# A change to a kernel

A Trainium2 kernel in raw Bass. Each change is traced through the code before it is run; then its result is given, and at the end why.

## The inputs

From the reference program:

~~~python
D_MODEL = 1024
BATCH = 1
SEQ = 128
DEPTH = 2
DEC_BATCH = 1
DEC_SEQ = 512
PAST_LEN = 128
GRID_W = 64
HEAD_DIM = 64
N_BRANCH = 4
BRANCH_DIM = D_MODEL // N_BRANCH
NA_HEADS = BRANCH_DIM // HEAD_DIM
NA_WIN_H = 8
NA_WIN_W = 16
NA_QCOLS = 16
NA_KCOLS = 32
SWA_Q_HEADS = BRANCH_DIM // HEAD_DIM
SWA_KV_HEADS = 2
SWA_WINDOW = 128
SWA_BLOCK = 128
FNET_GROUPS = 4
FNET_GROUP_DIM = BRANCH_DIM // FNET_GROUPS
DIFF_HEADS = 4
DIFF_V_DIM = BRANCH_DIM // DIFF_HEADS
DIFF_QK_DIM = DIFF_V_DIM // 2
D_FF = ((-(-8 * D_MODEL // 3)) + 255) // 256 * 256
Q_BLOCK = 128
ROPE_BASE = 10000.0
NORM_EPS = 1e-6
NEG_INF = -1e30
NA_W = NA_HEADS * HEAD_DIM
SWA_QW = SWA_Q_HEADS * HEAD_DIM
SWA_KW = SWA_KV_HEADS * HEAD_DIM
FNET_W = FNET_GROUPS * FNET_GROUP_DIM
DIFF_QKW = DIFF_HEADS * 2 * DIFF_QK_DIM
DIFF_VW = DIFF_HEADS * DIFF_V_DIM
SPLIT_SIZES = (NA_W, NA_W, NA_W, SWA_QW, SWA_KW, SWA_KW, FNET_W, DIFF_QKW, DIFF_QKW, DIFF_VW)
kernel_name = "hybrid_flow_prefix_step"
~~~

The reference program's inputs, by name, type and shape:

~~~text
x_prompt: float32 [1, 128, 1024]
x_sample: float32 [1, 512, 1024]
cache_na_kv: float32 [1, 2, 2, 128, 4, 64]
cache_swa_kv: float32 [1, 2, 2, 128, 2, 64]
cache_diff_kv: float32 [1, 2, 2, 128, 4, 64]
c: float32 [1, 1024]
c_ctx: float32 [1024]
norm1_g: float32 [2, 1024]
norm2_g: float32 [2, 1024]
ada_w: float32 [2, 1024, 6144]
ada_b: float32 [2, 6144]
w_in: float32 [2, 1024, 2304]
na_rpb: float32 [2, 4, 15, 31]
swa_sink: float32 [2, 4]
diff_lambda: float32 [2, 4, 32]
diff_subln_g: float32 [2, 64]
w_branch: float32 [2, 4, 256, 1024]
w_gate: float32 [2, 1024, 4096]
b_gate: float32 [2, 4096]
w_o: float32 [2, 1024, 1024]
w_ffn_in: float32 [2, 1024, 5632]
w_ffn_out: float32 [2, 2816, 1024]
final_norm_g: float32 [1024]
~~~

## The kernel

This version passes the check below. Parts that the changes do not touch are left out, as marked.

~~~python
from contextlib import ExitStack
import math
import numpy as np
import concourse.bass as bass
from concourse import mybir
F32 = mybir.dt.float32
F32R = mybir.dt.float32r
ALU = mybir.AluOpType
ACT = mybir.ActivationFunctionType
AX = mybir.AxisListType
P = 128
DM = 1024
KD = DM // P
NCTX, NLAT = 128, 512
T = NCTX + NLAT
TH = T // 2
TILES = T // P
L = 2
DFF = 2816
HD = 64
GRID_W = 64
PAST = 128
KEYS = NLAT + PAST
EPS = 1e-6
SC_HEAD = HD ** -0.5
LOWEST = -3.0e38
SC_DIFF = 32 ** -0.5
NA_Q, SWA_Q, DIFF_Q, NA_K, DIFF_K, SWA_K = 0, 2, 4, 6, 8, 10
IN_A, IN_B = 10, 8
QK = IN_A + 1
V_NA, V_SWA, V_DIFF = 0, 256, 384
NBR = 4
# ... lines 33 to 49 left out
NS = NLAT // 2 + 1
PAIRS = [("na", t, c) for t in (None, 0, 1, 2, 3) for c in range(2)] + \
        [("swa", t, c) for t in (None, 0, 1, 2, 3) for c in range(2)] + \
        [("df", t, h) for t in (None, 0, 1, 2, 3) for h in range(4)]
NP = len(PAIRS)
F_OF = [sum(1 if k == "df" else 2 for k, _, _ in PAIRS[:p]) for p in range(NP + 1)]
NF = F_OF[NP]
# ... lines 57 to 59 left out
def step_order():
    first = NBR * KD - KD
    jobs = [[(n, k) for k in range(STEPS)] for n in range(N_GATE)]
    order = [step for n in range(first) for step in jobs[n]]
    order += jobs[first][:KD] + jobs[first + 1][:KD] + jobs[first][KD:] + jobs[first + 1][KD:]
    return order + [step for n in range(first + 2, N_GATE) for step in jobs[n]]
# ... lines 66 to 75 left out
        kind, t, _ = PAIRS[p]
# ... lines 77 to 105 left out
C_ID, C_ONE, C_RS, C_RD, C_CB, C_SB, C_C1, C_S1, NCC = [i * P for i in range(9)]
def build(nc, xT, ada, adb, win, wgu, wo, wff, wfa, wfb, vec, cond, fgv, cst, rope, dft, bias, ckT, cvt,
          yT, okT, ovt):
    with ExitStack() as ctx:
        def sem(name):
            return ctx.enter_context(nc.semaphore(name))
# ... lines 112 to 118 left out
        TB = 4 * T
# ... lines 120 to 122 left out
        x = at(a_, "x", [P, KD, T])
        rstd, sqacc = at(a_ + KD * TB, "rstd", [P, T]), at(a_ + (KD + 1) * TB, "sqacc", [P, T])
        qk = at(a_, "qk", [P, QK, T])
        H = at(b_, "H", [P, 2, KD, T], F32R)
        adae = at(b_, "adae", [P, 2 * AG_E, 4, KD * P])
        V = at(c_, "V", [P, TILES, 640])
        G = at(c_, "G", [P, 2, FA, T], F32R)
        BR = at(e_, "BR", [P, 2, 4, T], F32R)
        dfs = at(e_, "dfs", [P, 4, 2 * NLAT])
        mg = at(d_, "mg", [P, KD, T])
        xn = mg
        ft, ftp = at(d_, "ft", [P, 2, 2, NLAT]), at(d_ + 16 * NLAT, "ftp", [P, 2, 2, NCTX])
        fs = at(d_, "fs", [P, 2, NS])
        rp = [at(e_ + 2 * TB, "rp0", [P, 2, NLAT]), at(e_ + 6 * TB, "rp1", [P, 2, NLAT])]
# ... lines 137 to 144 left out
        tmp = at(room(4 * TB), "tmp", [P, 4, T])
        wst = at(room(2 * FA * P * 4), "wst", [P, 2, FA * P])
        wr = at(room(4 * FA * P * 4), "wr", [P, 2, 2, FA * P], F32R)
        con = at(room(NCC * 4), "con", [P, NCC])
        cds = at(room(KD * 32 * 4), "cds", [P, KD, 32])
        vc = at(room(NV * 4), "vc", [P, NV])
        cd = at(room(KD * 2 * 4), "cd", [P, KD, 2])
        fg = at(room(KD * 4), "fg", [P, KD])
        mod = at(room(48 * 2 * 4), "mod", [P, 48, 2])
        am = at(room(2 * KD * 2 * 4), "am", [P, 2, KD, 2])
        st = at(room(96 * 4), "st", [P, 96])
        assert where <= 229344, where
        nm, rs, rv = st[:, 0:4], st[:, 4:8], st[:, 64:72]
        lam2, neglam, c1 = st[:, 12:14], st[:, 14:15], st[:, 16:18]
        epst = st[:, 18:19]
        rt = st[:, 72:72 + TILES]
# ... lines 161 to 166 stand in the diff
        def halves(ap):
            return ap.rearrange("p (h t) -> p h t", h=2)
        ld_x, ld_c, ld_v, ld_cd, ld_r, ld_f = [sem(n) for n in ("ld_x", "ld_c", "ld_v", "ld_cd", "ld_r", "ld_f")]
        st_x, ld_d = sem("st_x"), sem("ld_d")
        cond_wide = sem("cond_wide")
        ld_a = [sem(f"ld_a{i}") for i in range(2 * AG_E)]
        ld_m, ld_m2, ada_round = sem("ld_m"), sem("ld_m2"), sem("ada_round")
        grow_out, group_turned = sem("grow_out"), sem("group_turned")
        ld_w = [sem(f"ld_w{i}") for i in range(2)]
        ld_b = [sem(f"ld_b{i}") for i in range(2)]
        ld_ck, ld_cv = sem("ld_ck"), sem("ld_cv")
        st_k, st_y = sem("st_k"), sem("st_y")
        w_hi = [sem(f"w_hi{i}") for i in range(2)]
        w_lo = [sem(f"w_lo{i}") for i in range(2)]
        lin = [sem(f"lin{i}") for i in range(2)]
        drained = [sem(f"drained{i}") for i in range(2)]
        split = sem("split")
        a_hi = sem("a_hi")
        br_hi, br_lo = sem("br_hi"), sem("br_lo")
        norm_x = sem("norm_x")
        h_hi = sem("h_hi")
        a_f = sem("a_f")
        v_f = sem("v_f")
        a_own, v_own = sem("a_own"), sem("v_own")
        sq = sem("sq")
        sqs = sem("sqs")
        nsum = sem("nsum")
        nrt = sem("nrt")
        diag = sem("diag")
        nbc = sem("nbc")
        nrs = sem("nrs")
        cond_ready = sem("cond_ready")
# ... lines 199 to 205 stand in the diff
        bt_done = sem("bt_done")
        fin = sem("fin")
        SPLITS = (KD, KD, KD, FA, FB)
        SP0 = [sum(SPLITS[:i]) for i in range(6)]
        PER_SPL = SP0[5]
        PER_VF = 1 + KD // 2 + KD
        S_H1, S_MG, S_H2, S_GA, S_GB = range(5)
        HI0, PER_HI = {S_MG: 0, S_GA: KD, S_GB: KD + FA}, KD + FA + FB
        PER_BR = 2 * NBR
        N_DF = sum(1 for k, _, _ in PAIRS if k == "df")
        def odd_h(l, k):
            return l * PER_VF + (k + 1) // 2
        def gate0(l):
            return 1 + l * PER_DR + D0[GATE]
        def combs(l, p):
            return l * N_DF + p - (NP - N_DF) + 1
# ... lines 222 to 226 left out
        ident, ones = con[:, C_ID:C_ID + P], con[:, C_ONE:C_ONE + P]
        class Own:
            def __init__(self, eng, s):
                self.eng, self.s, self.n = eng, s, 0
            def mark(self, ins):
                self.n += 1
                ins.then_inc(self.s, 1)
            def wait(self):
                self.eng.wait_ge(self.s, self.n)
            def step(self, ins):
                self.mark(ins)
                self.wait()
        def next_places(p):
            return [n for q in ((p - 1, "b"), (p - 1, "z"), (p, "a"), (p, "x")) for n in ups_in(*q)]
        def turn_at(l, c):
            if l and c == 2:
                return 0
            i = c // 4 - 1
            return groups_in(l)[i] if c % 4 == 0 and 0 <= i < len(groups_in(l)) else None
        def rounds_late(l):
# ... lines 247 to 253 stand in the diff
            for started in (*w_lo, *lin, *drained):
                sy.sem_inc(started, 1)
            sy.dma_start(cd[:], cond).then_inc(ld_cd, 16)
            sy.dma_start(con[:], cst).then_inc(ld_c, 16)
            sy.dma_start(vc[:], vec[0]).then_inc(ld_v, 16)
            sy.dma_start(x[:], xT).then_inc(ld_x, 16)
            def weight(l, stage, src, j, s, skip=0):
                n = l * PER_SLOT + SLOT0[stage] // 2 + j
                sy.wait_ge(w_lo[s], 1 + n)
                sy.dma_start(wst[:, s, 0:UNITS[stage] * P], src[l, 2 * j + s + skip]).then_inc(ld_w[s], 16)
            def job_weight(l, n):
                s = n % 2
                sy.wait_ge(w_lo[s], 1 + l * PER_SLOT + SLOT0[GATE] // 2 + n // 2)
                sy.dma_start(wst[:, s, 0:UNITS[GATE] * P], wgu[l, job(n)[2]]).then_inc(ld_w[s], 16)
            def quad(l, first, r, n):
                sy.wait_ge(ada_round, n)
                sy.dma_start(sm[:], adb[l, bass.ds(first + 4 * r, 4)].rearrange("c p k -> p c k")).then_inc(ld_m, 16)
            def pair_bias(l, p):
# ... lines 272 to 277 left out
                elif kind == "swa" and t is not None and c == 0:
# ... lines 279 to 281 left out
                    sy.dma_start(bt[:, t % 2, NLAT - n * P:NLAT], bias[l, t, 4, :, lo * P:(lo + n) * P]).then_inc(ld_b[t % 2], 16)
                    sy.dma_start(bt[:, t % 2, NLAT:KEYS], bias[l, t, 4, :, NLAT:KEYS]).then_inc(ld_b[t % 2], 16)
# ... lines 284 to 288 left out
            for l in range(L):
                for c in range(2, IN_A + IN_B):
                    weight(l, W_IN, win, c // 2, c % 2)
                    i = (c - 3) // 2
                    if c % 2 and c >= 3 and i < 2 * len(groups_in(l)):
                        rnd = 2 * groups_in(l)[0] + i
                        quad(l, 8 * AG_E, rnd, rounds_late(l) + rnd)
                    if c == 6:
                        sy.wait_ge(lin[0], 1 + l * PER_DR + 1)
                        sy.dma_start(dfs[:], dft.rearrange("c p k -> p c k")).then_inc(ld_d, 16)
                        sy.dma_start(ck[:], ckT[l]).then_inc(ld_ck, 16)
                for n in range(2):
                    job_weight(l, n)
                sy.wait_ge(ada_round, rounds_late(l) + 2 * AG_L - 2)
                sy.dma_start(cv[:], cvt[l]).then_inc(ld_cv, 16)
                pair_bias(l, 2)
                sy.wait_ge(f1, 2 * l + 2)
                for i in range(2):
                    sy.dma_start(rp[i][:], rope[:, 2 * i:2 * i + 2]).then_inc(ld_r, 16)
                for s in range(2):
# ... lines 309 to 314 stand in the diff
                for p in range(NP + 1):
                    if p >= 2 and p + 1 < NP:
                        pair_bias(l, p + 1)
# ... lines 318 to 323 stand in the diff
                    sy.wait_ge(st_x, 16 * KD * l)
                for k in range(KD):
                    if ahead + k < N_GATE:
                        job_weight(l, ahead + k)
                    sy.dma_start(x[:, k, :], (xs if l else xT)[:, k, :]).then_inc(ld_x, 16)
                for s in range(2):
                    weight(l, W_O, wo, 0, s)
                sy.wait_ge(lin[1], gate0(l) + N_GATE)
                for t, ready, rnd in ((sm, ld_m, 2 * AG_L - 2), (smc, ld_m2, 2 * AG_L - 1)):
                    sy.dma_start(t[:], adb[l, 8 * AG_E + 4 * rnd:8 * AG_E + 4 * rnd + 4].rearrange("c p k -> p c k")).then_inc(ready, 16)
                with sy.Fori(1, SLOTS[W_O] // 2) as j:
                    for s in range(2):
                        weight(l, W_O, wo, j, s)
                if l + 1 < L:
                    for s in range(2):
                        weight(l, FF_A, wff, 0, s)
                    sy.wait_ge(drained[0], 1 + l * PER_DR + D0[W_O])
# ... lines 341 to 381 left out
            sy.wait_ge(ld_r, 32 * L)
        @block.tensor
        def _(pe):
            def product(out, w, act, k, first, last):
                for i, (wi, ai) in enumerate(((0, 0), (0, 1), (1, 0))):
# ... lines 387 to 392 left out
            def chunk(l, stage, j, s, act, kk, ready=None, halfway=None):
                pe.wait_ge(drained[s], 1 + l * PER_DR + D0[stage] + j)
                for n, k in enumerate(kk):
# ... lines 396 to 414 left out
            def fill(l, p, place):
                for n, k in FILL.get((p, place), ()):
# ... lines 417 to 424 left out
                    else:
                        if k == KD:
                            pe.wait_ge(drained[1], gate0(l) + n)
                            pe.wait_ge(br_lo, l * PER_BR + 2 * (n // KD) + 2)
# ... lines 429 to 443 left out
            def norm_sum(n):
                pe.wait_ge(ld_c, 16)
                pe.wait_ge(sqs, n)
                for t in range(TILES):
                    mm = pe.matmul(ss[0][:, 0, t:t + 1], sqacc[:, t * P:(t + 1) * P], ones[:, 0:1], start=True, stop=True)
                mm.then_inc(nsum, 1)
            def norm_spread(n):
                for t in range(TILES):
                    pe.wait_ge(diag, n * TILES + t + 1)
                    mm = pe.matmul(sflat[0][:, t * P:(t + 1) * P], ones, rstd[:, t * P:(t + 1) * P], start=True, stop=True)
                mm.then_inc(nbc, 1)
            def unit(p, u):
                kind, t, c = PAIRS[p]
                if kind == "na":
                    return NA_Q + c, NA_K + c, 64 * u, 64, c
                if kind == "swa":
                    return SWA_Q + c, SWA_K, 64 * u, 64, 2
                return DIFF_Q + c // 2, DIFF_K + c // 2, (c % 2) * 64 + 32 * u, 32, 3 + c // 2
            def scores(l, p):
                kind, t, c = PAIRS[p]
                if p == 0:
# ... lines 465 to 472 stand in the diff
                    pe.wait_ge(ld_ck, 16 * (l + 1))
                lo, n = span_of(kind, t)
                q0 = 0 if t is None else NCTX + t * P
                if n:
                    for u in range(2):
                        qc, kc, r, m, _ = unit(p, u)
                        pe.matmul(sflat[u][:, NLAT - n * P:NLAT], qk[r:r + m, qc, q0:q0 + P],
                                  qk[r:r + m, kc, NCTX + lo * P:NCTX + (lo + n) * P], start=True, stop=True)
                if p:
                    pe.wait_ge(o_out, l * NF + F_OF[p])
                for u in range(2):
                    qc, kc, r, m, cc = unit(p, u)
                    pe.matmul(sflat[u][:, NLAT:KEYS], qk[r:r + m, qc, q0:q0 + P],
                              qk[r:r + m, kc, 0:NCTX] if t is None else ck[r:r + m, cc, :], start=True, stop=True)\
                        .then_inc(s_ready, 1)
            def turn_probs(l, p):
                kind, t, c = PAIRS[p]
                _, n = span_of(kind, t)
                for u in range(F_OF[p + 1] - F_OF[p]):
# ... lines 492 to 498 left out
            def values(l, p):
                kind, t, c = PAIRS[p]
                lo, n = span_of(kind, t)
                for u in range(F_OF[p + 1] - F_OF[p]):
                    f = F_OF[p] + u
                    pe.wait_ge(pt_out, l * NF + f + 1)
                    if l * NF + f >= 2:
                        pe.wait_ge(o_out, l * NF + f - 1)
                    if t is not None:
                        pe.wait_ge(ld_cv, 16 * (l + 1))
                    v0 = {"na": V_NA + (2 * c + u) * HD, "swa": V_SWA + u * HD, "df": V_DIFF + c * HD}[kind]
                    for j in range(4 - n, 5):
                        val = V[:, 0, v0:v0 + HD] if t is None else \
                            cv[:, v0:v0 + HD] if j == 4 else V[:, 1 + lo + j - (4 - n), v0:v0 + HD]
                        mm = pe.matmul(sflat[f % 2][:, KEYS:KEYS + HD], pts[:, f % 2, j * P:(j + 1) * P], val,
# ... lines 514 to 525 left out
            for l in range(L):
# ... lines 527 to 536 left out
                else:
                    pe.wait_ge(mods, 2 * l + 1)
                    quad_in(0)
                    modulate(ss[1], sm, 0)
                    norm_sum(l * 2 * KD + KD)
                    quad_in(1)
                    modulate(ss[1], smh, 1)
                    norm_spread(2 * l)
                late = AG_E + l * (AG_E + AG_L)
                for c in range(IN_A + IN_B):
# ... lines 547 to 559 left out
                    if c > IN_A:
# ... lines 561 to 565 left out
                        for t in range(TILES):
                            mm = pe.transpose(sflat[1][:, t * P:(t + 1) * P], tmp[:, 2 + b, t * P:(t + 1) * P], ident)
                        mm.then_inc(turned, 1)
                    if c % 2 and c < 4 * len(groups_in(l)):
                        quad_in(0)
                        modulate(ss[0], sm, c // 2 % 2)
                pe.wait_ge(mod_out, AG_L * (l + 1) - 1)
                pe.wait_ge(ld_d, 16 * (l + 1))
                for c in range(2):
                    pe.wait_ge(v_out, l * NV_TM + NV_TM - 1 + c)
                    for kc in range(4):
                        for i in range(2):
                            pe.matmul(ss[c][:, i, 0:NS], FU[:, 1 + kc, c * P:(c + 1) * P],
                                      dfs[:, kc, i * NLAT:i * NLAT + NS], start=(kc == 0), stop=(kc == 3))
                    for i in range(2):
                        mm = pe.matmul(ss[c][:, i, NLAT - P:NLAT], FU[:, 0, c * P:(c + 1) * P],
                                       con[:, C_C1 + i * P:C_C1 + (i + 1) * P], start=True, stop=True)
                    mm.then_inc(f1, 1)
                for s in range(2):
                    pe.wait_ge(drained[s], gate0(l))
                fill(l, 0, "f")
                pe.wait_ge(f2, 2 * l + 2)
                for c in range(2):
                    for i in range(2):
                        pe.matmul(ss[i][:, c, 0:NS], con[:, C_CB + i * P:C_CB + (i + 1) * P], ft[:, c, i, 0:NS],
                                  start=True, stop=True)
                for c in range(2):
                    for i in range(2):
                        mm = pe.matmul(ss[0][:, c, NLAT - P:NLAT], con[:, C_CB + i * P:C_CB + (i + 1) * P], ftp[:, c, i, :],
                                       start=(i == 0), stop=(i == 1))
                mm.then_inc(f3, 1)
                for p in range(NP + 1):
# ... lines 598 to 608 stand in the diff
                        fill(l, p, "x")
                        pe.wait_ge(br_lo, l * PER_BR + (4 if p == TURN_NA else 6))
                    if p:
                        values(l, p - 1)
                    fill(l, p, "b")
                    if p < NP:
                        scores(l, p)
                    fill(l, p, "z")
                pe.wait_ge(sub_d, l + 1)
                turn_branch(l, NP)
                fill(l, NP, "x")
                fill(l, NP + 1, "a")
                first_pair(l, W_O, S_MG)
                with pe.Fori(1, KD // 2) as j:
                    for s in range(2):
                        weights(l, W_O, j, s)
                        chunk(l, W_O, j, s, H, range(KD))
                quad_in(0)
                modulate(ss[1], sm, 0)
                norm_sum(l * 2 * KD + 2 * KD)
                quad_in(1)
                modulate(ss[1], smc, 1)
                norm_spread(2 * l + 1)
                for ff, out, inner in ((FF_A, OUT_A, S_GA), (FF_B, OUT_B, S_GB)):
                    if ff == FF_A and l + 1 < L:
                        for r in range(2 * AG_E):
# ... lines 635 to 645 left out
                            modulate(ss[0], sm, r % 2)
# ... lines 647 to 668 left out
        def _(act):
            own = Own(act, a_own)
            def root(n):
                act.wait_ge(nsum, n)
                act.activation(rt, ss[0][:, 0, 0:TILES], ACT.Sqrt, bias=epst, scale=1.0 / DM).then_inc(nrt, 1)
# ... lines 674 to 690 left out
            def h_hi_part(l, k):
                if k % 2 == 0:
                    act.wait_ge(norm_x, l * 2 * KD + k + 1)
                    act.activation(xn[:, k, 0:NCTX], xn[:, k, 0:NCTX], ACT.Identity, bias=mod[:, k, 0:1],
                                   scale=am[:, 0, k, 0:1])
                    own.step(act.activation(xn[:, k, NCTX:T], xn[:, k, NCTX:T], ACT.Identity,
# ... lines 697 to 700 left out
            def gate_tanh(l, jobs):
                for n in jobs:
# ... lines 703 to 705 left out
                    act.activation(halves(tmp[:, 2 + n % 2, :]), lp[0][:, :, 0:TH], ACT.Tanh,
                                   bias=vc[:, i:i + 1], scale=0.5).then_inc(drained[0], 1)
            def exps(l, p):
                kind, t, c = PAIRS[p]
                _, n = span_of(kind, t)
                lo = NLAT - n * P
                for u in range(2):
                    g = 2 * (l * NP + p) + u
                    act.wait_ge(s_pre, g + 1)
                    if p:
                        act.wait_ge(t_done, l * NF + min(F_OF[p - 1] + u + 1, F_OF[p]))
# ... lines 717 to 725 left out
            def probs_out(l, p):
                kind, t, c = PAIRS[p]
                lo = NLAT - span_of(kind, t)[1] * P
                for u in range(F_OF[p + 1] - F_OF[p]):
                    f = F_OF[p] + u
                    act.wait_ge(t_done, l * NF + f + 1)
                    if l * NF + f >= 2:
                        act.wait_ge(pv_done, l * NF + f - 1)
                    act.activation(pts[:, f % 2, lo:KEYS], sflat[u][:, lo:KEYS], ACT.Copy).then_inc(pt_out, 1)
            def branch_hi(l, i, gain=1.0):
                for c in range(2):
                    act.wait_ge(bt_done, l * 6 + 2 * (i - 1) + c + 1)
                    act.activation(BR[:, 0, 2 * (i % 2) + c, :], sflat[c][:, 0:T], ACT.Copy, scale=gain).then_inc(br_hi, 1)
            act.wait_ge(ld_cd, 16)
            own.step(act.activation(tmp[:, 2, 0:2 * KD], cd[:, :, :].rearrange("p k c -> p (k c)"), ACT.Silu))
            act.wait_ge(cond_ready, 1)
            act.activation(cds[:, :, 0:2], tmp[:, 2, 0:2 * KD].rearrange("p (k c) -> p k c", c=2), ACT.Copy)\
                .then_inc(cond_wide, 1)
            act.wait_ge(cond_wide, 1)
            def root_table():
                act.activation(st[:, 84:85], epst, ACT.Sqrt)
            act.wait_ge(ld_x, 16)
            for k in range(KD):
                if k >= 2:
                    act.wait_ge(sqs, k - 1)
                act.activation(tmp[:, 2 + k % 2, :], x[:, k, :], ACT.Square).then_inc(sq, 1)
# ... lines 752 to 756 left out
            for l in range(L):
# ... lines 758 to 763 left out
                act.activation(rstd[:], sflat[0][:, 0:T], ACT.Copy).then_inc(nrs, 1)
# ... lines 765 to 773 left out
                if l:
                    grow_copy(ss[1], AG_E + l * (AG_E + AG_L) + 1)
                if l:
                    act.wait_ge(st_x, 16 * KD * l)
                for c in range(IN_A + IN_B):
                    s = c % 2
                    act.wait_ge(lin[s], 1 + l * PER_DR + c // 2 + 1)
                    if c < IN_A or c == IN_A + NV_TM:
                        to = qk[:, c if c < IN_A else SWA_K, :]
                    else:
                        to = tmp[:, 2 + s, :]
                        if l * NV_TM + c - IN_A - 1 > 0:
                            act.wait_ge(turned, l * NV_TM + c - IN_A - 1)
                    act.activation(halves(to), lp[s][:, :, 0:TH], ACT.Copy, scale=SC_HEAD if c < DIFF_Q else 1.0)\
                        .then_inc(drained[s], 1)
                    weight_hi(behind(l, W_IN, c // 2, s))
                    if c % 4 == 3 and c < 4 * len(groups_in(l)):
                        grow_copy(ss[0], AG_E + l * (AG_E + AG_L) + groups_in(l)[c // 4] + 1)
# ... lines 792 to 794 left out
                own.step(act.activation(bg, bg, ACT.Copy, scale=0.5))
                act.wait_ge(f1, 2 * l + 1)
                act.activation(ft[:, 0, :, 0:NS], ss[0][:, :, 0:NS], ACT.Copy)
                act.activation(ftp[:, 0, :, :], ss[0][:, :, NLAT - P:NLAT], ACT.Copy).then_inc(f2, 1)
                act.wait_ge(f3, l + 1)
                for c in range(2):
                    act.activation(fs[:, c, :], ss[1][:, c, 0:NS], ACT.Copy, scale=(NLAT * HD) ** -0.5).then_inc(f_sin, 1)
                for c in range(2):
                    act.wait_ge(f4, 2 * l + c + 1)
                    act.activation(BR[:, 0, c, :], tmp[:, c, :], ACT.Copy).then_inc(br_hi, 1)
# ... lines 805 to 818 left out
                act.activation(srt, ssq, ACT.Sqrt, bias=epst, scale=1.0 / HD).then_inc(sub_s, 1)
# ... lines 820 to 833 left out
                def squares(stage, j, sq0):
                    for s in range(2):
                        act.wait_ge(drained[s], 1 + l * PER_DR + D0[stage] + j + 1)
                        act.wait_ge(sqs, sq0 + 2 * j + s - 1)
                        act.activation(tmp[:, 2 + s, :], x[:, 2 * j + s, :], ACT.Square).then_inc(sq, 1)
# ... lines 839 to 846 left out
                for k in range(KD):
                    act.wait_ge(norm_x, (l * 2 + 1) * KD + k + 1)
                    act.activation(H[:, 0, k, 0:NCTX], xn[:, k, 0:NCTX], ACT.Identity, bias=mod[:, 24 + k, 0:1])
                    act.activation(H[:, 0, k, NCTX:T], xn[:, k, NCTX:T], ACT.Identity, bias=mod[:, 24 + k, 1:2])\
                        .then_inc(h_hi, 1)
                grow_copy(ss[1], AG_E + l * (AG_E + AG_L) + AG_L)
                for ff, out, n, f0, sg in ((FF_A, OUT_A, FA, 0, S_GA), (FF_B, OUT_B, FB, FA, S_GB)):
                    def hidden(i, s):
                        act.wait_ge(lin[0], 1 + l * PER_DR + D0[ff] + i + 1)
                        act.activation(halves(tmp[:, 2 + s, :]), lp[0][:, :, 0:TH], ACT.Silu).then_inc(drained[0], 1)
# ... lines 857 to 859 left out
                        act.activation(G[:, 0, i, :] if isinstance(i, int) else G[:, 0, bass.ds(i, 1), :]
                                       .rearrange("p a t -> p (a t)"), tmp[:, s, :], ACT.Copy).then_inc(a_hi, 1)
                    ends = (0, n // 4, n // 2) if out == OUT_A and l + 1 < L else (0, n // 2)
                    for e in range(1, len(ends)):
# ... lines 864 to 870 left out
                        if len(ends) > 2:
                            grow_copy(ss[0], rounds_next(l) // 2 + e)
# ... lines 873 to 886 left out
        def _(ve):
            own = Own(ve, v_own)
            def rstd_of(n):
                ve.wait_ge(nrt, n)
                own.step(ve.reciprocal(rt, rt))
                for t in range(TILES):
                    ve.tensor_scalar(rstd[:, t * P:(t + 1) * P], ident, rt[:, t:t + 1], None, ALU.mult).then_inc(diag, 1)
                ve.wait_ge(nbc, n)
            def sum_square(n, k2):
                ve.wait_ge(sq, n)
                ve.tensor_tensor(sqacc[:], sqacc[:], tmp[:, 2 + k2, :], ALU.add).then_inc(sqs, 1)
                ve.wait_ge(sqs, n)
            def normalised(k, over_rms):
                ve.tensor_tensor(xn[:, k, :], x[:, k, :], over_rms, ALU.mult).then_inc(norm_x, 1)
            def odd(l, k):
                ve.wait_ge(norm_x, l * 2 * KD + k + 1)
                for a, b, c in ((0, NCTX, 0), (NCTX, T, 1)):
                    m = ve.tensor_scalar(xn[:, k, a:b], xn[:, k, a:b], am[:, 0, k, c:c + 1],
                                         mod[:, k, c:c + 1], ALU.mult, ALU.add)
                m.then_inc(v_f, 1)
            def weight_lo(at):
# ... lines 908 to 913 left out
                ve.tensor_tensor(wr[:, s, 1, 0:w], wst[:, s, 0:w], wr[:, s, 0, 0:w].bitcast(F32), ALU.subtract).then_inc(w_lo[s], 1)
# ... lines 915 to 917 left out
            def h_lo_part(l, k):
                ve.wait_ge(h_hi, l * 2 * KD + k + 1)
                ve.tensor_tensor(H[:, 1, k, :], xn[:, k, :], H[:, 0, k, :].bitcast(F32), ALU.subtract).then_inc(split, 1)
            def gains(which, scale, gain, n):
                for c in range(2):
                    m = ve.scalar_tensor_tensor(out=am[:, which, :, c], in0=mod[:, scale:scale + KD, c], scalar=1.0,
                                                in1=vc[:, gain:gain + KD], op0=ALU.add, op1=ALU.mult)
                m.then_inc(mods, 1)
                ve.wait_ge(mods, n)
            def residual(l, stage, j, s, gate):
                ve.wait_ge(lin[s], 1 + l * PER_DR + D0[stage] + j + 1)
                k = 2 * j + s
                for a, b, c in ((0, NCTX, 0), (NCTX, TH, 1), (TH, T, 1)):
                    h = a // TH
                    m = ve.scalar_tensor_tensor(out=x[:, k, a:b], in0=lp[s][:, h, a - h * TH:b - h * TH],
                                                scalar=mod[:, gate + 2 * j + s, c:c + 1], in1=x[:, k, a:b],
                                                op0=ALU.mult, op1=ALU.add)
                m.then_inc(drained[s], 1)
            def modulation(first, n, turned_groups, col, read=None):
                ve.wait_ge(group_turned, turned_groups)
                for c in range(2):
                    m = ve.tensor_tensor(mod[:, first:first + n, c], sflat[1][:, col + c:col + 2 * n:2],
                                         vc[:, V_ADAB + first:V_ADAB + first + n], ALU.add)
                if read is None:
                    own.step(m)
                else:
                    m.then_inc(read, 1)
            def merge(l, jobs):
                for n in jobs:
# ... lines 947 to 949 left out
                    gate, up = halves(tmp[:, 2 + n % 2, :]), lp[1][:, :, 0:TH]
                    first, last = n < KD, n >= (NBR - 1) * KD
                    if not first:
                        own.wait()
                    if last and kd:
                        ve.wait_ge(v_f, l * PER_VF + 1 + KD // 2 + kd)
                    ve.scalar_tensor_tensor(out=halves(mg[:, kd, :] if first else tmp[:, 1, :]), in0=gate, scalar=1.0, in1=up,
                                            op0=ALU.add, op1=ALU.mult).then_inc(drained[1], 1)
                    if not first:
                        ve.wait_ge(drained[1], gate0(l) + n + 1)
                        m = ve.tensor_tensor(mg[:, kd, :], mg[:, kd, :], tmp[:, 1, :], ALU.add)
                        if last:
                            m.then_inc(v_f, 1)
                        else:
                            own.mark(m)
            def maxima(l, p):
                kind, t, c = PAIRS[p]
                _, n = span_of(kind, t)
                lo = NLAT - n * P
                for u in range(2):
# ... lines 970 to 976 left out
                    if kind == "swa":
                        ve.tensor_copy(sp[:, u, KEYS:KEYS + 1], sink)
                    if kind == "swa" and not n:
                        own.step(ve.tensor_copy(sp[:, u, lo:KEYS], S[:, lo:KEYS]))
                        ve.tensor_reduce(mx, sp[:, u, lo:KEYS + 1], AX.X, ALU.max, negate=True).then_inc(s_pre, 1)
                    elif kind == "swa" or (kind == "na" and n):
                        if kind == "na":
                            slot = u
                            ve.wait_ge(ld_b[u], 16 * (l * 12 + p - 1))
                        else:
                            slot = t % 2
                            ve.wait_ge(ld_b[slot], 16 * (l * 12 + 8 + 2 * (t // 2) + 2))
                        own.step(ve.tensor_tensor_reduce(
                            out=sp[:, u, lo:KEYS], in0=S[:, lo:KEYS], in1=bt[:, slot, lo:KEYS], scale=1.0,
                            scalar=sink if kind == "swa" else LOWEST, op0=ALU.add, op1=ALU.max, accum_out=mx))
                        ve.tensor_scalar(mx, mx, -1.0, None, ALU.mult).then_inc(s_pre, 1)
# ... lines 993 to 1006 stand in the diff
                lo = NLAT - span_of(kind, t)[1] * P
                g = 2 * (l * NP + p)
                q, q8 = g % 4, g % 8
                ve.wait_ge(s_exp, g + 2)
                own.step(ve.reciprocal(rv[:, q8:q8 + 2], rs[:, q:q + 2]))
                if kind == "df":
                    own.step(ve.scalar_tensor_tensor(out=c1[:, 0:1], in0=rs[:, q:q + 1], scalar=neglam,
                                                     in1=rv[:, q8 + 1:q8 + 2], op0=ALU.mult, op1=ALU.mult))
                    ve.scalar_tensor_tensor(out=prob[:, 0, lo:KEYS], in0=prob[:, 1, lo:KEYS], scalar=c1[:, 0:1],
                                            in1=prob[:, 0, lo:KEYS], op0=ALU.mult, op1=ALU.add).then_inc(s_comb, 1)
            def outputs(l, p):
                kind, t, c = PAIRS[p]
                g = 2 * (l * NP + p)
                for u in range(F_OF[p + 1] - F_OF[p]):
                    f = F_OF[p] + u
                    h = {"na": 2 * c + u, "swa": c + 2 * u, "df": c}[kind]
                    tile = 0 if t is None else 1 + t
                    to = otm[:, tile, h * HD:(h + 1) * HD]
                    q8 = (g + u) % 8
                    ve.wait_ge(pv_done, l * NF + f + 1)
                    ve.tensor_scalar(to, sflat[f % 2][:, KEYS:KEYS + HD], rv[:, q8:q8 + 1], None, ALU.mult).then_inc(o_out, 1)
                    if kind == "df":
                        i = tile * 4 + h
                        ve.wait_ge(o_out, l * NF + f + 1)
                        own.step(ve.tensor_tensor_reduce(out=tmp[:, 0, 0:HD], in0=to, in1=to, scale=1.0, scalar=0.0,
                                                         op0=ALU.mult, op1=ALU.add, accum_out=ssq[:, i:i + 1]))
            def branch_lo(l, i, gain=None):
                for c in range(2):
                    ve.wait_ge(br_hi, l * PER_BR + 2 * i + c + 1)
                    hi, lo = BR[:, 0, 2 * (i % 2) + c, :].bitcast(F32), BR[:, 1, 2 * (i % 2) + c, :]
                    if gain is None:
                        m = ve.tensor_tensor(lo, sflat[c][:, 0:T], hi, ALU.subtract)
                    else:
                        m = ve.scalar_tensor_tensor(out=lo, in0=sflat[c][:, 0:T], scalar=gain, in1=hi,
                                                    op0=ALU.mult, op1=ALU.subtract)
                    m.then_inc(br_lo, 1)
            def early(l):
                ve.wait_ge(ld_v, 16 * (l + 1))
                modulation(0, KD * AG_E, AG_E + l * (AG_E + AG_L), MODS_EARLY)
                gains(0, 8, V_N1, 2 * l + 1)
            ve.memset(epst, EPS)
            ve.memset(cds[:], 0.0).then_inc(cond_ready, 1)
# ... lines 1049 to 1054 stand in the diff
                ve.wait_ge(ld_v, 16 * (l + 1))
                ah = l * PER_HI
                late = AG_E + l * (AG_E + AG_L)
                rstd_of(2 * l + 1)
                ve.wait_ge(nrs, l + 1)
                if not l:
                    for k in range(KD):
                        normalised(k, rstd[:])
                    for s in range(2):
                        weight_lo((0, W_IN, 0, s))
                    early(0)
                for k in range(KD + 2):
                    if l and k < KD:
                        normalised(k, rstd[:])
                    if k < KD and k % 2:
                        odd(l, k)
                    if k >= 2:
                        h_lo_part(l, k - 2)
                for c in range(IN_A + IN_B):
# ... lines 1074 to 1079 left out
                    if c > IN_A:
                        j = c - 1 - IN_A
                        ve.wait_ge(turned, l * NV_TM + j + 1)
                        to = V[:, :, j * P:(j + 1) * P] if j < 5 else FU[:, :, (j - 5) * P:(j - 4) * P]
                        ve.tensor_copy(to, sflat[1][:, 0:T].rearrange("p (t c) -> p t c", t=TILES)).then_inc(v_out, 1)
                    weight_lo(behind(l, W_IN, c // 2, c % 2))
                for i in range(2):
                    lv = vc[:, V_LAM + 64 * i:V_LAM + 64 * i + 64]
                    m = ve.tensor_tensor_reduce(out=tmp[:, i, 0:32], in0=lv[:, 0:32], in1=lv[:, 32:64], scale=1.0, scalar=0.0,
                                                op0=ALU.mult, op1=ALU.add, accum_out=lam2[:, i:i + 1])
                m.then_inc(v_f, 1)
                ve.wait_ge(a_f, l + 1)
                own.step(ve.tensor_tensor(neglam, lam2[:, 1:2], lam2[:, 0:1], ALU.subtract))
                own.step(ve.tensor_tensor(neglam, neglam, vc[:, V_LI:V_LI + 1], ALU.subtract))
                ve.wait_ge(f1, 2 * l + 2)
                ve.tensor_copy(ft[:, 1, :, 0:NS], ss[1][:, :, 0:NS])
                ve.tensor_copy(ftp[:, 1, :, :], ss[1][:, :, NLAT - P:NLAT]).then_inc(f2, 1)
                ve.wait_ge(f3, l + 1)
                for c in range(2):
                    ve.tensor_scalar(tmp[:, c, 0:NCTX], ss[0][:, c, NLAT - P:NLAT], (NCTX * HD) ** -0.5, None, ALU.mult)
                    ve.wait_ge(f_sin, 2 * l + c + 1)
                    ve.scalar_tensor_tensor(out=tmp[:, c, NCTX:NCTX + NS], in0=ss[0][:, c, 0:NS], scalar=(NLAT * HD) ** -0.5,
                                            in1=fs[:, c, :], op0=ALU.mult, op1=ALU.add)
                    ve.scalar_tensor_tensor(out=tmp[:, c, NCTX + NS:T], in0=ss[0][:, c, NS - 2:0:-1], scalar=(NLAT * HD) ** -0.5,
                                            in1=fs[:, c, NS - 2:0:-1], op0=ALU.mult, op1=ALU.subtract).then_inc(f4, 1)
                for c in range(2):
                    ve.wait_ge(br_hi, l * PER_BR + c + 1)
                    ve.tensor_tensor(BR[:, 1, c, :], tmp[:, c, :], BR[:, 0, c, :].bitcast(F32), ALU.subtract).then_inc(br_lo, 1)
# ... lines 1108 to 1123 stand in the diff
                    if p < NP:
                        sums(l, p)
                        jobs_lo(l, next_places(p))
                ve.memset(sqacc[:], 0.0).then_inc(sub_a, 1)
                ve.wait_ge(sub_s, l + 1)
                own.step(ve.reciprocal(ssq, srt))
                own.step(ve.tensor_scalar(srt, ssq, vc[:, V_LI + 1:V_LI + 2], None, ALU.mult))
                df = otm[:, :, :].rearrange("p t (h d) -> p t h d", h=4)
                ve.tensor_tensor(df, df, srt.rearrange("p (t h o) -> p t h o", t=TILES, o=1).to_broadcast([P, TILES, 4, HD]),
                                 ALU.mult).then_inc(sub_d, 1)
                jobs_lo(l, ups_in(NP - 1, "b") + ups_in(NP - 1, "z") + ups_in(NP, "a"))
                merge(l, ups_in(NP, "z"))
                jobs_lo(l, ups_in(NP, "z"))
                branch_lo(l, 3, vc[:, V_SUBG:V_SUBG + 1])
                merge(l, ups_in(NP, "x"))
                jobs_lo(l, ups_in(NP, "x"))
# ... lines 1140 to 1142 left out
                for k in range(KD):
                    ve.wait_ge(a_hi, ah + HI0[S_MG] + k + 1)
                    ve.scalar_tensor_tensor(out=H[:, 1, k, :], in0=mg[:, k, :], scalar=0.5, in1=H[:, 0, k, :].bitcast(F32),
                                            op0=ALU.mult, op1=ALU.subtract).then_inc(split, 1)
# ... lines 1147 to 1157 left out
                for k in range(KD + 2):
                    if k < KD:
                        for a, b, c in ((0, NCTX, 0), (NCTX, T, 1)):
                            m = ve.scalar_tensor_tensor(out=xn[:, k, a:b], in0=x[:, k, a:b], scalar=am[:, 1, k, c:c + 1],
                                                        in1=sflat[0][:, a:b], op0=ALU.mult, op1=ALU.mult)
                        m.then_inc(norm_x, 1)
                    if k == KD:
                        own.mark(ve.memset(sqacc[:], 0.0))
                    if k == KD + 1:
                        own.wait()
                    if k >= 2:
                        ve.wait_ge(h_hi, (l * 2 + 1) * KD + k - 1)
                        for a, b, c in ((0, NCTX, 0), (NCTX, T, 1)):
                            m = ve.scalar_tensor_tensor(out=H[:, 1, k - 2, a:b], in0=xn[:, k - 2, a:b],
                                                        scalar=mod[:, 24 + k - 2, c:c + 1],
                                                        in1=H[:, 0, k - 2, a:b].bitcast(F32), op0=ALU.add, op1=ALU.subtract)
                        m.then_inc(split, 1)
                for ff, out, n, f0, sg in ((FF_A, OUT_A, FA, 0, S_GA), (FF_B, OUT_B, FB, FA, S_GB)):
                    def hidden(i, s):
# ... lines 1177 to 1179 left out
                        ve.tensor_tensor(halves(tmp[:, s, :]), lp[1][:, :, 0:TH], halves(tmp[:, 2 + s, :]), ALU.mult)\
# ... lines 1181 to 1186 left out
                        ve.tensor_tensor(g[1], tmp[:, s, :], g[0].bitcast(F32), ALU.subtract).then_inc(split, 1)
# ... lines 1188 to 1204 left out
            for k in range(KD):
                ve.scalar_tensor_tensor(out=x[:, k, :], in0=x[:, k, :], scalar=fg[:, k:k + 1], in1=sflat[0][:, 0:T],
                                        op0=ALU.mult, op1=ALU.mult).then_inc(fin, 1)
def constants():
    f8 = np.float64
    con = np.zeros((P, NCC), f8)
    con[:, C_ID:C_ID + P] = np.eye(P)
    con[:, C_ONE:C_ONE + P] = 1
    rope = np.zeros((P, 4, NLAT), np.float32)
    rows, cols = np.arange(NLAT) // GRID_W, np.arange(NLAT) % GRID_W
    for n, (w, c0) in enumerate(((64, C_RS), (32, C_RD))):
        half, quarter = w // 2, w // 4
        inv = np.float32(10000.0) ** (-np.arange(quarter, dtype=np.float32) * np.float32(2.0) / np.float32(half))
        for p in range(P):
# ... lines 1219 to 1222 left out
            if e < quarter:
                con[p + quarter, c0 + p] = -1
            else:
                con[p - quarter, c0 + p] = 1
    a64 = 2 * np.pi * (np.outer(np.arange(64), np.arange(64)) % 64) / 64
    for g in range(2):
        con[64 * g:64 * g + 64, C_CB + 64 * g:C_CB + 64 * g + 64] = np.cos(a64)
        con[64 * g:64 * g + 64, C_SB + 64 * g:C_SB + 64 * g + 64] = -np.sin(a64)
    a = 2 * np.pi * (np.outer(np.arange(P), np.arange(P)) % P) / P
    con[:, C_C1:C_C1 + P], con[:, C_S1:C_S1 + P] = np.cos(a), np.sin(a)
    a = 2 * np.pi * (np.outer(np.arange(NLAT), np.arange(NLAT)) % NLAT) / NLAT
    dft = np.stack([np.cos(a), np.sin(a)], 1).reshape(4, P, 2 * NLAT)
    return con.astype(np.float32), rope, dft.astype(np.float32)
def biases(rpb):
    tok = np.arange(NLAT)
# ... lines 1238 to 1242 left out
    out = np.zeros((L, 5, NLAT, KEYS), np.float32)
    out[:, :4, :, :NLAT] = np.where(valid, rpb[:, :, dr, np.clip(dc, 0, 30)], np.float32(-1e30))
    out[:, 4, :, :NLAT] = np.where(np.abs(tok[None, :] - tok[:, None]) <= 128, 0, -1e30).astype(np.float32)
# ... lines 1246 to 1252 left out
def kernel(**inputs):
    import concourse.bacc as _bacc
    from concourse.bass_utils import run_bass_kernel_spmd as _run
    I = {k: np.asarray(v) for k, v in inputs.items()}
# ... lines 1257 to 1260 left out
    A = {"xT": np.ascontiguousarray(x.T.reshape(KD, P, T).transpose(1, 0, 2))}
# ... lines 1262 to 1265 left out
    swq = w[:, :, 768:1024].reshape(L, DM, 4, HD)[:, :, [0, 2, 1, 3]].reshape(L, DM, 256)
# ... lines 1267 to 1296 left out
    args = [nc.dram_tensor(n, a.shape, mybir.dt.from_np(a.dtype), kind="ExternalInput").ap() for n, a in A.items()]
    for n, shape in (("yT", (P, KD, T)), ("okT", (L, P, 5, NCTX)), ("ovt", (L, NCTX, 640))):
        args.append(nc.dram_tensor(n, shape, F32, kind="ExternalOutput").ap())
    build(nc, *args)
    out = _run(nc, [A], core_ids=[0]).results[0]
    y = out["yT"].transpose(1, 0, 2).reshape(DM, T).T
    ok, ov = out["okT"].transpose(0, 2, 1, 3), out["ovt"]
    back = lambda k, h: k.reshape(L, h, HD, NCTX).transpose(0, 3, 1, 2)
    pair = lambda k, v, h: np.ascontiguousarray(np.stack([back(k, h), v.reshape(L, NCTX, h, HD)], 1)[None])
    return (np.ascontiguousarray(y[:NCTX])[None], np.ascontiguousarray(y[NCTX:])[None],
            pair(ok[:, 0:2], ov[:, :, 0:256], 4), pair(ok[:, 4:5], ov[:, :, 256:384], 2),
            pair(ok[:, 2:4], ov[:, :, 384:640], 4))
~~~

## The check

Each version is built for the chip and then run in the instruction-level simulator with its race detector on. The run must end, and the outputs must be finite and agree with the reference within bounds. A version can fail by a data race, a semaphore race, a deadlock, NaN or inf, wrong values, a read of memory that it has not written, or a refusal by the build. The simulator fills memory that was never written with NaN and refuses most reads of bytes that still belong to an earlier tile. The race detector takes semaphore waits and drains, with what follows from them, as order. Queue order serves between TensorE's matmuls and transposes, except in the row-tile case below; on another engine it does not order a compute instruction's write after an earlier compute instruction's read, whatever the distance. It also counts as data races, when nothing orders them, two engines on one PSUM bank and 32-partition quadrant, reads included; two matmuls from different row tiles of one tiling mode into one bank and quadrant; and two Pool instructions in which different Q7 cores both read or both write the same 16 partitions, the cores being counted from each operand's start partition. A wait on an engine's compute instruction covers its earlier compute instructions. Most reads of SBUF or PSUM bytes last written under another tensor's name are refused, padding included.

## Change 1, to the kernel above

~~~diff
--- before.py
+++ after.py
@@ -161,6 +161,8 @@
         ssq, srt = st[:, 20:40], st[:, 40:60]
         sel = st[:, 80:82]
         xs = nc.dram_tensor("xs", (P, KD, T), F32, kind="Internal").ap()
+        rq = nc.dram_tensor("rq", (7, 2 * P, NLAT), F32, kind="Internal").ap()
+        nsg = st[:, 86:88]
         lp = [ctx.enter_context(nc.psum_tensor(f"lp{i}", [P, 2, 512], F32)) for i in range(2)]
         ss = [ctx.enter_context(nc.psum_tensor(f"ss{i}", [P, 2, 512], F32)) for i in range(2)]
         sflat = [t[:, :, :].rearrange("p a b -> p (a b)") for t in ss]
@@ -199,7 +201,7 @@
         mods, mod_out = sem("mods"), sem("mod_out")
         turned, v_out = sem("turned"), sem("v_out")
         f1, f2, f3, f4, f_sin = [sem(n) for n in ("f1", "f2", "f3", "f4", "f_sin")]
-        rot, rot_read, roped = sem("rot"), sem("rot_read"), sem("roped")
+        st_r, ld_t, rot_read, roped = sem("st_r"), sem("ld_t"), sem("rot_read"), sem("roped")
         s_ready, s_pre, s_exp, s_comb = sem("s_ready"), sem("s_pre"), sem("s_exp"), sem("s_comb")
         t_done, pt_out, pv_done, o_out = sem("t_done"), sem("pt_out"), sem("pv_done"), sem("o_out")
         sub_a, sub_s, sub_d = sem("sub_a"), sem("sub_s"), sem("sub_d")
@@ -247,7 +249,9 @@
             return 2 * AG_E + l * ROUNDS
         def rounds_next(l):
             return rounds_late(l) + 2 * AG_L
-        TURNS = [(c, C_RS) for c in (SWA_Q, SWA_Q + 1, SWA_K)] + [(c, C_RD) for c in (DIFF_Q, DIFF_Q + 1, DIFF_K, DIFF_K + 1)]
+        TURNS = [(c, HD // 2) for c in (SWA_Q, SWA_Q + 1, SWA_K)] + \
+            [(c, HD // 4) for c in (DIFF_Q, DIFF_Q + 1, DIFF_K, DIFF_K + 1)]
+        TURN_AT = 2
         block = ctx.enter_context(nc.Block())
         @block.sync
         def _(sy):
@@ -309,6 +313,10 @@
                     sy.wait_ge(drained[s], gate0(l))
                 for n, c in enumerate((NA_K, NA_K + 1, DIFF_K, DIFF_K + 1, SWA_K)):
                     sy.dma_start(okT[l, :, n], qk[:, c, 0:NCTX]).then_inc(st_k, 16)
+                for n, (c, w) in enumerate(TURNS):
+                    to = rq[n].rearrange("(b i r) t -> i b r t", i=2, r=w)
+                    for i in range(2):
+                        sy.dma_start(to[i], qk[:, c, NCTX:T]).then_inc(st_r, 16)
                 sy.wait_ge(v_out, l * NV_TM + 5)
                 sy.dma_start(ovt[l], V[:, 0, :]).then_inc(st_k, 16)
                 ahead = 2
@@ -318,6 +326,16 @@
                     for n in starts_in(p):
                         job_weight(l, n + 2)
                         ahead = n + 3
+                    n = p + 1 - TURN_AT
+                    if 0 <= n < len(TURNS):
+                        w = TURNS[n][1]
+                        sy.wait_ge(st_r, 32 * len(TURNS) * (l + 1))
+                        if n:
+                            sy.wait_ge(roped, l * len(TURNS) + n)
+                        else:
+                            sy.wait_ge(br_lo, l * PER_BR + 2)
+                        sy.dma_start(tmp[:, 0, 0:NLAT], rq[n].rearrange("(b r) t -> b r t", r=2 * w)[:, w // 2:w // 2 + w, :])\
+                            .then_inc(ld_t, 16)
                 sy.wait_ge(s_ready, 2 * NP * (l + 1))
                 sy.wait_ge(st_k, 16 * 6 * (l + 1))
                 if l:
@@ -465,8 +483,6 @@
                     pe.wait_ge(f4, 2 * l + 2)
                 else:
                     pe.wait_ge(pt_out, l * NF + F_OF[p])
-                if 1 <= p <= len(TURNS):
-                    pe.wait_ge(rot_read, l * len(TURNS) + p)
                 if p == TURN_NA - 1:
                     pe.wait_ge(roped, (l + 1) * len(TURNS))
                 if p == 2:
@@ -598,11 +614,6 @@
                     if p:
                         turn_probs(l, p - 1)
                     fill(l, p, "a")
-                    if 1 <= p <= len(TURNS):
-                        pe.wait_ge(pt_out, l * NF + F_OF[p - 1] + 1)
-                        n = p - 1
-                        pe.matmul(ss[0][:, 0, :], con[:, TURNS[n][1]:TURNS[n][1] + P], qk[:, TURNS[n][0], NCTX:T],
-                                  start=True, stop=True).then_inc(rot, 1)
                     if p in (TURN_NA, TURN_SWA):
                         pe.wait_ge(pt_out, l * NF + F_OF[p])
                         turn_branch(l, p)
@@ -993,14 +1004,16 @@
                     else:
                         own.step(ve.tensor_reduce(mx, S[:, lo:KEYS], AX.X, ALU.max))
                         ve.tensor_scalar(mx, mx, -(1.0 if kind == "na" else SC_DIFF), None, ALU.mult).then_inc(s_pre, 1)
-            def rotate(l, n):
-                ve.wait_ge(rot, l * len(TURNS) + n + 1)
-                ve.tensor_tensor(tmp[:, 0, 0:NLAT], ss[0][:, 0, :], rp[n >= 3][:, 1, :], ALU.mult).then_inc(rot_read, 1)
             def rotated(l, n):
-                c = TURNS[n][0]
-                ve.wait_ge(rot_read, l * len(TURNS) + n + 1)
-                own.step(ve.tensor_tensor(tmp[:, 1, 0:NLAT], qk[:, c, NCTX:T], rp[n >= 3][:, 0, :], ALU.mult))
-                ve.tensor_tensor(qk[:, c, NCTX:T], tmp[:, 0, 0:NLAT], tmp[:, 1, 0:NLAT], ALU.add).then_inc(roped, 1)
+                c, i = TURNS[n][0], int(n >= 3)
+                if n == 0:
+                    ve.wait_ge(ld_r, 32 * (l + 1))
+                ve.wait_ge(ld_t, 16 * (l * len(TURNS) + n + 1))
+                ve.scalar_tensor_tensor(out=tmp[:, 0, 0:NLAT], in0=tmp[:, 0, 0:NLAT], scalar=nsg[:, i:i + 1], in1=rp[i][:, 1, :],
+                                        op0=ALU.mult, op1=ALU.mult).then_inc(rot_read, 1)
+                ve.tensor_tensor(tmp[:, 1, 0:NLAT], qk[:, c, NCTX:T], rp[i][:, 0, :], ALU.mult).then_inc(rot_read, 1)
+                ve.wait_ge(rot_read, 2 * (l * len(TURNS) + n + 1))
+                ve.tensor_tensor(qk[:, c, NCTX:T], tmp[:, 1, 0:NLAT], tmp[:, 0, 0:NLAT], ALU.subtract).then_inc(roped, 1)
                 ve.wait_ge(roped, l * len(TURNS) + n + 1)
             def sums(l, p):
                 kind, t, c = PAIRS[p]
@@ -1049,6 +1062,8 @@
             own.step(ve.memset(sqacc[:], 0.0))
             ve.wait_ge(ld_c, 16)
             own.step(ve.tensor_reduce(sel, ident.rearrange("p (j r) -> p r j", j=4)[:, 0:2, :], AX.X, ALU.add))
+            for i, c0 in enumerate((C_RS, C_RD)):
+                own.step(ve.tensor_reduce(nsg[:, i:i + 1], con[:, c0:c0 + P], AX.X, ALU.add))
             for k in range(KD):
                 sum_square(k + 1, k % 2)
             for l in range(L):
@@ -1108,16 +1123,12 @@
                 for p in range(NP + 1):
                     if p in (TURN_NA, TURN_SWA):
                         branch_lo(l, 1 if p == TURN_NA else 2)
-                    if 1 <= p <= len(TURNS):
-                        if p == 1:
-                            ve.wait_ge(ld_r, 32 * (l + 1))
-                        rotate(l, p - 1)
                     if p:
                         outputs(l, p - 1)
                     if p < NP:
                         maxima(l, p)
-                    if 1 <= p <= len(TURNS):
-                        rotated(l, p - 1)
+                    if 0 <= p - TURN_AT < len(TURNS):
+                        rotated(l, p - TURN_AT)
                     for place in ((p - 1, "z"), (p, "a"), (p, "x"), (p, "b")):
                         if place != (NP, "x"):
                             merge(l, ups_in(*place))
~~~

### Trace

1. Hunks in order.
- Setup: DRAM scratch `rq` (7, 256, 512) and `nsg = st[:, 86:88]`.
- Semaphores: `rot` goes; `st_r` and `ld_t` come.
- `TURNS` carries widths 32 (three entries) and 16 (four); `TURN_AT = 2`.
- Sync: 14 stores of `qk` into `rq` per layer, then seven loads into `tmp[:, 0, 0:512]` in the pair loop.
- TensorE: the `rot_read` wait in `scores` and the rotation matmul into `ss[0]` bank 0 go.
- VectorE: `rotate` goes; `rotated` is rewritten and runs at p = 2..8 instead of 1..7; `nsg` is reduced from `con`.

2. Does the scratch layout give the right permutation? For w = 32, `"(b i r) t -> i b r t"` gives b = 4, so `to[i]` row (b, r) is row 64b + 32i + r. Both i store source row 32b + r, and together they fill all 256 rows. The load takes rows 16..47 of each 64: r = 16..31, then 0..15. For w = 16, b = 8 and the load takes rows 8..23 of each 32: r = 8..15, then 0..7. In `constants`, w = 64 has quarter 16 and w = 32 has quarter 8, with partners `p + quarter` and `p - quarter`. The permutation matches, and every byte loaded was written.

3. Is the sign right? The matmul gave -q[p+quarter] for e < quarter, else +q[p-quarter]. `nsg` sums row k over columns. A row with e < quarter is the partner of a column at k+quarter and holds +1; a row with e ≥ quarter holds -1. So `nsg` is the negated sign. `tmp[:, 0]` becomes -(rotation × sin), and `tmp[:, 1] - tmp[:, 0]` restores the plus. C_RS pairs with i = 0 for n < 3 and C_RD with i = 1, as `rp` does.

4. Is `nsg` written in time and in free columns? Printed uses of `st` near it are 80:82 (`sel`), 84:85 (`root_table`) and 72:77 (`rt`), all under 96 columns. `ve.wait_ge(ld_c, 16)` precedes the reductions, and each is an `own.step`, so the later pointer scalar is not stale, the hazard the Trainium skill's vector page describes. Operands are fp32 in SBUF from partition 0, legal for `scalar_tensor_tensor`.

5. Stores: who wrote `qk`? Sync waits `drained[s] >= gate0(l)` for both s, after every W_IN copy. Could VectorE overwrite `qk` while a store reads it? `sy.wait_ge(st_r, 32 * len(TURNS) * (l + 1))` asks 224 in layer 0 and 448 in layer 1, the full 14 × 16 per layer. Only then is a load issued, and `rotated` waits on `ld_t`. The same wait orders DRAM store before DRAM load.

6. `ld_t`: can two loads share the count? Load n ≥ 1 waits `roped >= 7l + n`, raised by `rotated(n-1)` after it waited `ld_t >= 16(7l + n)`. One load is in flight at a time. Load 0 of layer 1 comes after sync waited `s_ready >= 60`, hence after the scores at `TURN_NA - 1` that wait `roped >= 7`. That chain also orders layer 1's stores to `rq` after layer 0's last load.

7. `tmp[:, 0]` before load 0: VectorE writes it for the FNet result, ScalarE reads it for `BR` and VectorE reads it for the low part. Sync waits `br_lo >= 8l + 2`; those increments come from instructions behind `br_hi >= 8l + c + 1`. Both readers are covered. Before load n, `roped` covers the subtract that read the row. `merge` uses `tmp[:, 1]` and 2..3, and the `df` use in `outputs` starts only at p = 21.

8. `tmp[:, 1]`: formerly `rot_read` was waited before this write. Does the new write race with an earlier VectorE read of `tmp[:, 1, :]`, such as the one for the FNet low part? The new `ld_t` wait reaches back to the FNet `br_lo` for load 0 and to an earlier `roped` for later loads. At p = 2..8, `maxima` also runs first. These pairs are `na` with t set, so the branch does `own.step(ve.tensor_tensor_reduce(...))`, whose wait covers all earlier VectorE instructions. A later `merge` that writes `tmp[:, 1]` comes after `ve.wait_ge(roped, ...)`. That closes this row for all seven trips.

9. Inside `rotated`: two increments of `rot_read`, then a wait for 2(7l + n + 1): 2 at first, 8 at l = 0, n = 3, and 28 at l = 1, n = 6. It orders both products before the subtract, and the `qk` read before the `qk` write.

10. Can sync and VectorE lock? Sync trip p (1..7) issues load p-1 after `roped` reaches 7l + p-1, which VectorE raises in its own trip p. That rotation needs load p-2, issued in sync trip p-1. `maxima(l, p)` needs bias p, issued in trip p-1 or, for p = 2, before the loop. `pair_bias(l, p + 1)` and the `starts_in(p)` weights go out ahead of the new wait. TensorE fills before `values` and `scores` of trip p need weights whose low halves VectorE already made in earlier trips, so those were loaded. Trip 1 needs only `st_r` and the FNet `br_lo`. The bodies of `pair_bias`, `starts_in` and `jobs_lo` are left out; the printed order shows no cycle.

11. Is the last rotation, at p = 8, in time? The first swa pair is 10. TensorE waits `roped >= 7(l+1)` at `TURN_NA - 1`. The definition of `TURN_NA` is left out, but turning the NA branch needs `outputs` of pair 9, made in trip 10, so 11 fits. A wait at pair 10 comes after trip 8 and before the first swa or df read.

12. `rp` lies over `BR[:, :, 2:4]`. Loads of `rp` are waited by `ld_r >= 32(l+1)` at n = 0. The NA branch overwrites that memory only after `bt_done`, behind TensorE's `roped` wait, so the later last read is still safe.

13. Removed waits on TensorE: did `rot_read` guard anything else? In `scores`, `pt_out >= l*NF + F_OF[p]` covers ScalarE's reads of `sflat[u]`. `outputs` reads columns 640..703 in bank 1, while the first score matmuls write bank 0; the bank 1 matmul waits `o_out`. In `values`, `pt_out >= f + 1` stands by itself. With the rotation matmul gone, bank 0 of `ss[0]` has fewer users. VectorE's lost `rot` wait is replaced in `outputs` by `pv_done` and in `maxima` by its own input waits.

14. DMA legality: the SBUF sides keep 128 partitions in dim 0 with a contiguous 512-element row; the DRAM sides are (4, 32, 512) or (8, 16, 512) with equal element counts. Does the builder accept 2-D against 3-D shapes? The Trainium skill does not say; its partition rule limits only the SBUF side, and that side is plain. Descriptor counts are far below the 65,535 limit. This stays as residual risk.

15. Weighing: permutation, sign, counts and both scratch rows come out right, and no race or cycle follows from the printed lines. The riskiest new access is the load into `tmp[:, 0, 0:NLAT]`, closed by `sy.wait_ge(br_lo, l * PER_BR + 2)` at first and by `sy.wait_ge(roped, l * len(TURNS) + n)` later. What remains is a build refusal over the differing DMA shapes, or a hidden line. The forecast is a pass.

Verdict before the run: it passes the check (chance of passing: 83 in 100).

### Result

The version passed the check. It also gave the right result on a Trainium2 chip.

## Why change 1 passed

A near version failed with a semaphore race:

~~~text
SemaphoreRace: SP (I-195) waits for semaphore $161 st_r >= 32, which can be met by SP (I-174) (incremented it to 16), SP (I-175) (incremented it to 32) and also by SP (I-186) (incremented it to 208), SP (I-187) (incremented it to 224): on hardware the wait may pass after either.
~~~

From that version to this one:

~~~diff
--- before.py
+++ after.py
@@ -330,5 +330,5 @@
                     if 0 <= n < len(TURNS):
                         w = TURNS[n][1]
-                        sy.wait_ge(st_r, 32 * (l * len(TURNS) + n + 1))
+                        sy.wait_ge(st_r, 32 * len(TURNS) * (l + 1))
                         if n:
                             sy.wait_ge(roped, l * len(TURNS) + n)
~~~

The weak point is the round trip through DRAM. In each layer SP issues fourteen stores of `qk` into `rq`, all with `.then_inc(st_r, 16)`, and the loads then read `rq[n]` back. `sy.wait_ge(st_r, 32 * len(TURNS) * (l + 1))` keeps this right: it asks for 224 in layer 0 and 448 in layer 1, which is every store issued so far, so only one set of increments can meet it.

The near version waited `32 * (l * len(TURNS) + n + 1)`, which is 32 for the first load. The message says that I-174 and I-175 can meet this 32, and so can I-186 and I-187, which the run took to 208 and 224. The count does not name the stores of `rq[0]`, so the load could read scratch that had not landed.

The rule stands in the message and in the Trainium skill's DMA page: completion is not FIFO per issuing engine, and increments of several DMAs in flight on one semaphore fill each other's counts.

The row that is loaded into is protected separately, by `br_lo` for load 0 and by `roped` for later loads. `ld_t` never has two loads in flight.

The trace in hindsight. Step 5 decided it: 14 × 16 = 224 per layer, waited for in full before any load. It read this mainly as cover for `qk` and DRAM order, and did not say why a smaller count would fail. Step 6 is false in one number: "sync waited `s_ready >= 60`". `PAIRS` has 10 + 10 + 20 = 40 entries, so `2 * NP * (l + 1)` is 80 in layer 0; the argument stands with 80. Steps 10 and 11 rested partly on left-out lines, among them `TURN_NA`, and step 3 on the unprinted definition of `e`. The result settles the doubt of step 14 about DMA shapes and that of step 10 about a cycle.

To carry over. When a change sends data through DRAM with several DMAs counting on one semaphore, check that each wait before a read-back asks for the total of all increments issued so far, save those ordered after the increments that it counts; a partial count without that order does not name the stores that have landed.
